# Two-layer transformer trunk: gated delta-rule mixer, forgetting attention, feed-forward blocks

A Trainium2 kernel in Tile, and a series of changes to it. Each change is traced through the code, then its result is given.

Python generators append instructions as `Item` objects to a plan that models engine times, and `ordered` then regroups them and fixes the order in which they are issued. Each weight unit lands in a `wf` tile and is split into a high and a low F32R part (`wh`, `wl` for most units), and `product` sums three matmuls per contraction step into a PSUM bank. In the first layer, `recurrence` carries the state `S` of each of the eight heads through four chunks of 128 tokens, using the PSUM tags `sm` and `ob` and small SBUF tags such as `rhs`, `y`, `S`, `ms` and `junk`. The generators wait for one another by named signals and for PSUM slots by entries such as `"#ob"`. Tile adds the semaphores and makes a tile's first write wait for a free slot of its tag.

## The inputs

The reference program's inputs, by name, type and shape:

~~~text
x: float32 [1, 512, 1024]
pre_mix_norm: float32 [2, 1024]
post_mix_norm: float32 [2, 1024]
pre_ffn_norm: float32 [2, 1024]
post_ffn_norm: float32 [2, 1024]
w_ffn_in: float32 [2, 1024, 5632]
w_ffn_out: float32 [2, 2816, 1024]
gdn_w_in: float32 [1, 1024, 4112]
gdn_conv: float32 [1, 4, 3072]
gdn_a_log: float32 [1, 8]
gdn_dt_bias: float32 [1, 8]
gdn_out_norm: float32 [1, 128]
gdn_w_out: float32 [1, 1024, 1024]
kv_norm: float32 [1024]
w_kv: float32 [1024, 2064]
b_forget: float32 [16]
fox_w_q: float32 [1, 1024, 1024]
fox_w_o: float32 [1, 1024, 1024]
~~~

## The kernel

This version passes the check below. Parts that the changes do not touch are left out, as marked.

~~~python
from contextlib import ExitStack
import numpy as np
import concourse.bass as bass
import concourse.tile as tile
from concourse import mybir
from concourse._compat import with_exitstack
from concourse.tensor_handle import DRamTensorHandle, PSumTensorHandle, SBTensorHandle
F32 = mybir.dt.float32
F32R = mybir.dt.float32r
BF16 = mybir.dt.bfloat16
AF = mybir.ActivationFunctionType
ALU = mybir.AluOpType
AX = mybir.AxisListType
P = 128
T = 512
D = 1024
KT = D // P
NC = T // P
GH = 8
FH = 16
DFF = 2816
FT = DFF // P
EPS = 1e-6
NEG = -1e30
ORDERED = {mybir.EngineType.PE, mybir.EngineType.DVE, mybir.EngineType.Activation, mybir.EngineType.Pool,
           mybir.EngineType.SP}
SLACK = 0.1
NEVER = 1e9
class Tile:
    def __init__(self, tag, index, pool, shape, dt, name, kw):
        self.tag, self.index, self.name, self.tile = tag, index, name, None
        self.before, self.last, self.cells, self.uses, self.first = None, None, {}, [], None
        space = str(pool.space)
        handle = PSumTensorHandle if bass.MemoryType.PSUM in space else DRamTensorHandle if bass.MemoryType.DRAM in space else SBTensorHandle
        self.proto = handle(name, shape, dt).ap()
        self.make = lambda: pool.tile(shape, dt, name=name, **kw)
    def real(self):
        if self.tile is None:
            self.tile = self.make()
        return self.tile
class View:
    def __init__(self, tensor, steps, proto):
        self.tensor, self.steps, self.proto = tensor, steps, proto
    def __getattr__(self, name):
# ... lines 45 to 47 left out
    def __getitem__(self, key):
        return View(self.tensor, (*self.steps, ("__getitem__", (key,), {})), self.proto[key])
# ... lines 50 to 66 left out
CELLS = {}
class Item:
    def __init__(self, eng, call, op, args, kw, plan):
        self.eng, self.call, self.op, self.args, self.kw = eng, call, op, args, kw
        self.on = "SP" if op == "dma_start" else eng
        self.busy, self.late, self.shares, self.outs, self.ins, self.grid = plan.noted
        self.step = plan.step
    def issue(self):
        real = lambda v: v.real() if isinstance(v, View) else v
        self.call(*[real(v) for v in self.args], **{k: real(v) for k, v in self.kw.items()})
class Group:
    def __init__(self, index, item):
        self.index, self.on, self.items, self.busy = index, item.on, [item], item.busy
        self.late, self.shares, self.grid = item.late, item.shares, item.grid
        self.before, self.after = {}, {}
def change(old, new):
    if None in (old, new) or old == new:
        return 0.0
    return 0.09 if new[0] and not old[0] else 0.05 if old[1:] != new[1:] else 0.0
class Plan:
    def __init__(self):
        self.free = dict.fromkeys(("PE", "DVE", "ACT", "POOL", "SP"), 0.0)
        self.written, self.read = {}, {}
        self.base, self.tags, self.bufs, self.held = {}, {}, {}, set()
        self.shared, self.finish, self.grid = [], 0.0, None
        self.items, self.step = [], 0
    def now(self):
        return self.free["PE"]
    def idle_until(self, t):
        self.free["PE"] = max(self.free["PE"], t)
    def engine(self, eng, name):
# ... lines 98 to 100 left out
                def emit(*args, **kw):
                    plan.note(name, op, args, kw)
                    plan.items.append(Item(name, getattr(eng, op), op, args, kw, plan))
                return emit
        return Planned()
    def tile(self, tag, bufs, pool, shape, dt, name):
        names = self.tags.setdefault(tag or name, [])
        self.bufs[tag or name] = bufs
# ... lines 109 to 121 left out
    def parts(ap):
# ... lines 123 to 125 left out
        return range(lo // P, hi // P + 1)
    def hold(self, t, on=True):
        (self.held.add if on else self.held.discard)(t.tensor.name)
    def drop(self, t):
        self.read[t.tensor.name] = {0: 0.0}
    def slot(self, tag):
# ... lines 132 to 135 left out
        old = names[-bufs].name
        if not self.read.get(old) or old in self.held:
            return NEVER
        return max(v for d in (self.written, self.read) for v in d.get(old, {}).values())
    def ready(self, *aps):
        t = 0.0
        for ap in aps:
            name = ap.tensor.name
            d = self.written.get(name, {})
            t = max([t, self.base.get(name, 0.0)] + [d.get(i, 0.0) for i in self.parts(ap)])
        return t
    def cost(self, eng, op, out, ins, kw):
        n = 1
        for d in out.shape[1:]:
            n *= d
        psum = any(bass.MemoryType.PSUM in str(a.space) for a in ins)
        if eng == "SP" or op == "dma_start":
            return n * 4 * out.shape[0] / 380e3, 2.0 if eng == "SP" else 5.0
        if eng == "PE":
            w = ins[0]
            rows, cols = w.shape[0], out.shape[0]
            if w.dtype == F32R:
                t = max(0.109, n / 2400 + 0.0135)
            elif w.dtype == BF16:
                t = n / 2400 + 0.01
            elif op == "transpose":
                t = 0.109
            elif rows <= 32:
                t = 0.026
            elif rows <= 64:
                t = 0.117
            elif cols == 64:
                t = 0.112 * n / P
            elif cols == 32:
                t = 0.03
            else:
                t = 2 * max(0.111, n / 1200)
            self.grid = (w.dtype == F32R, rows <= 32, rows <= 64, cols <= 64)
            return t, 0.2
        if eng == "ACT":
            m = 1
            for d in ins[0].shape[1:]:
                m *= d
            t = (m + (172 if psum else 224)) / 1200
            if not isinstance(kw.get("scale", 1.0), float):
                t += 0.09
            if kw.get("accum_out") is not None:
                t += 0.19
            return t, 0.06
        if eng == "POOL":
            if op == "memset":
                return 0.1 + n / 960, 0.06
# ... lines 188 to 241 left out
def groups_of(items):
# ... lines 243 to 254 left out
        def after(other, lat):
            if other is not g:
                follow[other] = max(follow.get(other, -1.0), lat)
# ... lines 258 to 295 left out
    return groups
def listed(groups, key, backward=False):
    fore, aft = ("after", "before") if backward else ("before", "after")
    need = {g: len(getattr(g, fore)) for g in groups}
    est = dict.fromkeys(groups, 0.0)
    engines = ("PE", "DVE", "ACT", "POOL", "SP")
    avail = {e: [] for e in engines}
    for g in groups:
        if not need[g]:
            avail[g.on].append(g)
    free = dict.fromkeys(engines, 0.0)
    start, shared, grid = {}, [], None
    while True:
        best = None
        for e in engines:
            if avail[e]:
                at = max(free[e], min(est[g] for g in avail[e]))
                if best is None or at < best[0]:
                    best = (at, e)
        if best is None:
            break
        at, e = best
        can = [g for g in avail[e] if est[g] <= at + 1e-9]
        g = min(can, key=lambda g: (key[g], g.index))
        if e == "PE" and g.grid != grid:
            same = [o for o in can if o.grid == grid and key[o] < key[g] + STAY]
            if same:
                g = min(same, key=lambda g: (key[g], g.index))
        avail[e].remove(g)
        if g.shares:
            for a, b in shared:
                if a < at + g.busy and b > at:
                    at = b
        start[g] = at
        end = at + g.busy
        if g.grid is not None:
            end += change(g.grid, grid) if backward else change(grid, g.grid)
            grid = g.grid
        free[e] = end
        if g.shares:
            shared = sorted([x for x in shared if x[1] > best[0] - 1] + [(at, end)])
        for o, lat in getattr(g, aft).items():
            need[o] -= 1
            est[o] = max(est[o], at if lat < -1 else end + lat)
            if not need[o]:
                avail[o.on].append(o)
    assert len(start) == len(groups)
    return start
def ordered(items):
    groups = groups_of(items)
    key = {g: g.index for g in groups}
    best = None
    for _ in range(ROUNDS):
        start = listed(groups, key)
        span = max(start[g] + g.busy for g in groups)
        if best is None or span < best[0]:
            best = (span, start)
        LOG.append(span)
        back = listed(groups, {g: -(start[g] + g.busy) for g in groups}, True)
        key = {g: -(back[g] + g.busy) for g in groups}
    start = best[1]
    return sorted(groups, key=lambda g: (start[g], g.index)), start
ROUNDS = 4
STAY = 0.0
LOG = []
@with_exitstack
def trunk(
    ctx: ExitStack,
    tc: tile.TileContext,
    xT: bass.AP,
    gains: bass.AP,
    cst: bass.AP,
    conv: bass.AP,
    heads: bass.AP,
    w_small: bass.AP,
    w_gdn: bass.AP,
    w_gdn_out: bass.AP,
# ... lines 373 to 381 left out
):
    nc = tc.nc
    plan = Plan()
    PE, DVE, ACT, POOL, SP = (
# ... lines 386 to 388 left out
    def pool(name, bufs=1, **kw):
        return ctx.enter_context(tc.tile_pool(name=name, bufs=bufs, **kw))
# ... lines 391 to 400 left out
    def nm(s):
        counter[0] += 1
        return f"{s}_{counter[0]}"
    def t2(tag, bufs, dt=F32, p=None):
        return plan.tile(tag, bufs, (p or kpool), [P, T], dt, nm(tag))
    def a_tile():
        return t2("a", 8, p=apool)
    def w_tile():
        return t2("w", 8)
    def h_pair(dt=F32R):
        return plan.tile("h", 8, hpool, [P, 2, T], dt, nm("h"))
    def b_pair(dt=F32R):
        return plan.tile("b", 23, bpool, [P, 2, T], dt, nm("b"))
    def small(shape, tag, bufs, dt=F32):
        return plan.tile(tag, bufs, spool, shape, dt, nm(tag))
    def bank(tag, bufs):
        return plan.tile(tag, bufs, psum, [P, T], F32, nm(tag))
    def prj():
        return bank("prj", 3)
    def mid():
        return bank("mid", 2)
    def sm():
        return bank("sm", 2)
    def obank():
        return bank("ob", 1)
    def f(ap):
        return ap.bitcast(F32)
    def ck(c, n=P):
        return slice(c * n, (c + 1) * n)
    cst_sb = plan.tile(None, 1, const, [P, 2, P], F32, "cst_sb")
# ... lines 431 to 433 left out
    gains_sb = plan.tile(None, 1, const, [P, gains.shape[1]], F32, "gains_sb")
    heads_sb = plan.tile(None, 1, const, [P, 32], F32, "heads_sb")
    conv_sb = plan.tile(None, 1, const, [P, 24, 4], F32, "conv_sb")
    def gain(i, kt):
        return gains_sb[:, i * KT + kt : i * KT + kt + 1]
    PRE_MIX, POST_MIX, PRE_FFN, POST_FFN, KVN = 0, 2, 4, 6, 8
    onorm = gains_sb[:, 9 * KT : 9 * KT + 1]
    identb = plan.tile(None, 1, const, [P, P], BF16, "identb")
    negb = plan.tile(None, 1, const, [P, P], BF16, "negb")
    negq = plan.tile(None, 1, const, [P, P], BF16, "negq")
    SLR = plan.tile(None, 1, const, [P, P], F32R, "SLR")
    ones = plan.tile(None, 1, const, [P, P], F32, "ones")
    mhalf = plan.tile(None, 1, const, [P, NC], F32, "mhalf")
    phalf = plan.tile(None, 1, const, [P, NC], F32, "phalf")
    junk0 = plan.tile(None, 1, const, [P, 1], F32, "junk0")
# ... lines 449 to 451 left out
    def signal(name, after=0.0):
        signals[name] = max(plan.now(), current[0][5], plan.finish)
    def spawn(gen, prio=0.0):
        tasks.append([prio, len(tasks), plan.now(), gen, (), 0.0])
# ... lines 456 to 501 left out
    def land(pieces=1):
        i = len(landed)
        src, n, _, cols, _, _ = seq[i]
        t = plan.tile("wf", 4, wpool, [P, KT, P], F32, nm("wf"))
        landed.append(t)
        step = n // pieces
        return [lambda k=k: SP.dma_start(out=t[:, k : k + step, :cols], in_=src[:, k : k + step])
                for k in range(0, n, step)]
    def halve(pieces=1, act=ACT, dve=None):
        i = len(ready)
        _, n, eng, cols, thin, ahead = seq[i]
        t = landed[i]
        if ahead:
            hi, lo = (b_pair().rearrange("p a (b c) -> p (a b) c", c=P) for _ in range(2))
        else:
            hi = plan.tile("wh", 4, wpool, [P, KT, P], F32R, nm("wh"))
            ring.append(i)
        if ahead:
            ready.append((hi, lo))
        elif not thin:
            lo = plan.tile("wl", 4, wpool, [P, KT, P], F32R, nm("wl"))
            ready.append((hi[:, :, :cols], lo[:, :, :cols]))
        else:
            lo = hi[:, :, cols:]
            ready.append(hi[:, :, : 2 * cols])
        landed[i] = None
        left[i] = n * T
        index[hi.tensor.name] = i
        step = n // pieces
        def piece(k):
            a, h, l = (w[:, k : k + step, :cols] for w in (t, hi, lo))
            act.activation(h, a, AF.Copy)
            (dve or eng).tensor_tensor(out=l, in0=a, in1=f(h), op=ALU.subtract)
        return [lambda k=k: piece(k) for k in range(0, n, step)]
    left = {}
    ring = []
    def landing():
        while len(landed) < min(used[0] + 5 + AHEAD, len(ready) + 4, len(seq)):
            for go in land():
                go()
# ... lines 542 to 550 left out
    def halver():
        while len(ready) < len(seq):
            i = len(ready)
            if seq[i][5]:
                yield ("#b",)
            elif len(ring) > 3:
                yield (f"left{ring[-4]}",)
            yield (lambda: 0.0 if used[0] >= i else min(plan.free["DVE"], plan.free["POOL"]) - 0.4,)
            if len(ready) == i:
                next_halves()
    def calm(x=0.3):
        return lambda: plan.free["DVE"] - x
    def unit():
        i = used[0]
        used[0] += 1
        while len(ready) <= i:
            next_halves()
        landing()
        return ready[i]
# ... lines 570 to 574 left out
    MM = 0.216
    def product(ps, w, k, xp, first, last, tok=slice(0, T)):
        hi, lo = w
        PE.matmul(ps, lhsT=hi[:, k], rhs=xp[:, 0, tok], start=first, stop=False)
        PE.matmul(ps, lhsT=lo[:, k], rhs=xp[:, 0, tok], start=False, stop=False)
        PE.matmul(ps, lhsT=hi[:, k], rhs=xp[:, 1, tok], start=False, stop=last)
        spent(hi, tok.stop - tok.start)
    def thin_product(ps, w, k, xp):
        for i in range(2):
            PE.matmul(ps[0:32], lhsT=w[:, k], rhs=xp[:, i], start=k == 0 and i == 0, stop=k == KT - 1 and i == 1)
        spent(w, T)
    def products(ps, w, h, n=KT, first=True, last=True, tok=slice(0, T)):
        for k in range(n):
            yield (max(plan.base[ps.tensor.name], plan.ready(w[0][:, k], w[1][:, k], h[k][:, 0, tok], h[k][:, 1, tok])),)
            product(ps, w, k, h[k], first and k == 0, last and k == n - 1, tok)
    def split(pair, src):
        ACT.activation(pair[:, 0], src, AF.Copy)
        DVE.tensor_tensor(out=pair[:, 1], in0=src, in1=f(pair[:, 0]), op=ALU.subtract)
    HALF = (slice(0, T // 2), slice(T // 2, T))
    def accumulate(acc, src, k, tok, act=ACT, dve=DVE):
        sq = w_tile() if k else acc
        act.activation(sq[:, tok], src, AF.Square)
        if k:
            dve.tensor_tensor(out=acc[:, tok], in0=acc[:, tok], in1=sq[:, tok], op=ALU.add)
    def token_sums(ps, src, chunks):
        for c in chunks:
            for b in range(4):
                PE.matmul(ps[ck(b, 32), c : c + 1], lhsT=src[:, c * P + b * 32 : c * P + b * 32 + 32],
                          rhs=ones[:, 0:1], start=True, stop=True)
    def token_rsqrt(acc, tok, r, use):
        cs = range(tok.start // P, tok.stop // P)
        sl = slice(cs[0], cs[-1] + 1)
        yield ("#sm", plan.ready(acc[:, tok]))
        ps = sm()
        token_sums(ps, acc, cs)
        m = small([P, NC], "tokr", 4)
        DVE.tensor_scalar(out=m[:, sl], in0=ps[:, sl], scalar1=1.0 / D, scalar2=EPS, op0=ALU.mult, op1=ALU.add)
        POOL.tensor_tensor(out=r[:, sl], in0=m[:, sl], in1=mhalf[:, sl], op=ALU.pow)
        yield ("done", "#mid")
        ps = mid()
        for c in cs:
            PE.transpose(ps[:, ck(c)], r[:, c : c + 1].broadcast_to([P, P]), ident)
        use(ps[:, tok])
    def halves_of(x, k, sets, hs, tok, act=ACT, dve=DVE):
        for (g, _), h in zip(sets, hs):
            hi, lo, src = h[k][:, 0, tok], h[k][:, 1, tok], x[k][:, tok]
            act.activation(hi, src, AF.Copy, scale=gain(g, k))
            dve.scalar_tensor_tensor(out=lo, in0=src, scalar=gain(g, k), in1=f(hi), op0=ALU.mult, op1=ALU.subtract)
    class Norm:
        def __init__(self, name, sets):
            self.name, self.sets = name, sets
            self.h = [[alloc() for _ in range(KT)] for _, alloc in sets]
            self.acc, self.rs, self.r = w_tile(), w_tile(), small([P, NC], "tokn", 2)
        def factor(self, i, tok):
            def use(ps):
                ACT.activation(self.rs[:, tok], ps, AF.Copy)
            yield from token_rsqrt(self.acc, tok, self.r, use)
            signal(f"{self.name}.rs{i}")
    def boundary(i, x, mix, acc, g, norm):
        tok = HALF[i]
        r = small([P, NC], "tokp", 2)
        banks = []
        yield from token_rsqrt(acc, tok, r, banks.append)
        plan.hold(banks[0])
        for k in range(KT + 1):
            yield (calm(),)
            if k < KT:
                m, xk = mix[k][:, tok], x[k][:, tok]
                DVE.scalar_tensor_tensor(out=m, in0=m, scalar=gain(g, k), in1=banks[0], op0=ALU.mult, op1=ALU.mult)
                (POOL if k % 4 else DVE).tensor_tensor(out=xk, in0=m, in1=xk, op=ALU.add)
            if k > 0:
                halves_of(x, k - 1, norm.sets[:1], norm.h[:1], tok, ACT, DVE)
                signal(f"{norm.name}.h{i}.{k - 1}", 0.5)
        plan.hold(banks[0], False)
        if i == 1:
            for j in range(2):
                spawn(statistics(j, x, norm), -2)
# ... lines 652 to 663 left out
    def mix_tiles():
        pairs = [b_pair(F32) for _ in range(KT // 2)]
        return [pairs[o // 2][:, o % 2] for o in range(KT)]
    def parts(n):
        return [range(k, min(k + KT, n)) for k in range(0, n, KT)]
    def out_products(ops, g, wait, x, norm_of, mix=None):
# ... lines 670 to 696 left out
        for o in range(early, KT - TAIL):
            yield ("#ob",) if wait and o == early else ("#prj",)
            ps = obank() if wait and o == early else prj()
            for r in parts(nk):
                yield from products(ps, unit(), ops[r[0] :], len(r), r[0] == 0, r[-1] == nk - 1)
# ... lines 702 to 713 left out
    TAIL = 3
    AHEAD = 3
    def add(w, eng, n=KT, cols=P, thin=False, ahead=False):
        seq.append((w, n, eng, cols, thin, ahead))
    def out_units(w, k0, nk, eng, tail=True):
        def one(o, e=None):
            for r in parts(nk):
                add(w[o][:, k0 + r[0] : k0 + r[-1] + 1], e or eng(), len(r))
        for o in range(KT - TAIL if tail else KT):
            one(o)
        if tail:
            for o in range(KT - TAIL, KT):
                one(o, DVE)
    def first_units(norm):
        ws = []
        yield ("#ob",)
        pss = [obank()]
        for _ in range(2):
            yield ("#prj",)
            pss.append(prj())
        for i, tok in enumerate(HALF):
            for group in ((0, 1), (2,)):
                for k in range(KT):
                    yield (f"{norm.name}.h{i}.{k}",)
                    for j in group:
                        if len(ws) <= j:
                            ws.append(unit())
                        product(pss[j][:, tok], ws[j], k, norm.h[0][k], k == 0, k == KT - 1, tok)
        return set_aside(pss)
    def set_aside(pss):
        raw = [b_pair(F32) for _ in range((len(pss) + 1) // 2)]
        raw = [raw[i // 2][:, i % 2] for i in range(len(pss))]
        for t, ps in zip(raw, pss):
            ACT.activation(t, ps, AF.Copy)
        return raw
    def softplus_parts(dst, src, tmp, act=ACT, dve=DVE):
        relu, e, z, z2 = (tmp() for _ in range(4))
        dve.tensor_scalar(out=relu, in0=src, scalar1=0.0, scalar2=None, op0=ALU.max)
        dve.scalar_tensor_tensor(out=e, in0=relu, scalar=-2.0, in1=src, op0=ALU.mult, op1=ALU.add)
        act.activation(e, e, AF.Exp)
        dve.tensor_scalar(out=z, in0=e, scalar1=2.0, scalar2=None, op0=ALU.add)
# ... lines 755 to 761 left out
        dve.scalar_tensor_tensor(out=dst, in0=e, scalar=2.0, in1=relu, op0=ALU.mult, op1=ALU.add)
    def token_logits(ps, norm, dst, n=2):
        rows = w_tile()
        m = n * 16
        DVE.tensor_tensor(out=rows[0:m], in0=ps[0:m], in1=norm.rs[0:m], op=ALU.mult)
        yield ("done", "#sm")
        ps = sm()
        for c in range(NC):
            PE.transpose(ps[:, ck(c, m)], rows[0:m, ck(c)], ident[0:m, 0:m])
        part = ps[:, 0 : NC * m].rearrange("p (c i h) -> p c i h", i=n, h=16)
        DVE.tensor_copy(dst, part[:, :, 0])
        if n == 2:
            DVE.tensor_tensor(out=dst, in0=part[:, :, 1], in1=dst, op=ALU.add)
    def sc(name, dt=F32):
        return plan.tile(None, 1, const, [P, NC, GH], dt, name)
    beta, g, eG, eGn, egl, w_t, u_t, q_t = (sc(n) for n in ("beta", "g", "eG", "eGn", "egl", "w_t", "u_t", "q_t"))
    ghl = plan.tile(None, 1, const, [P, 2, NC, GH], F32R, "ghl")
    EG, KA, og = [], [], [None] * GH
    diag = []
    def blocks():
        return b_pair(F32).rearrange("p a (b c) -> p (a b) c", c=32)
    def gates(ps, n0):
        yield ("n0.rs0",)
        ba = small([P, NC, 16], "ba", 1)
        yield from token_logits(ps, n0, ba)
        ealog = small([P, GH], "ealog", 1)
        ACT.activation(ealog, heads_sb[:, 0:8], AF.Exp)
        ta = small([P, NC, GH], "sp", 5)
        DVE.tensor_tensor(
            out=ta, in0=ba[:, :, 8:16], in1=heads_sb[:, 8:16].unsqueeze(1).broadcast_to([P, NC, GH]), op=ALU.add
        )
        softplus_parts(g, ta, lambda: small([P, NC, GH], "sp", 5), ACT, DVE)
        DVE.scalar_tensor_tensor(
            out=g, in0=g, scalar=-1.0, in1=ealog.unsqueeze(1).broadcast_to([P, NC, GH]), op0=ALU.mult, op1=ALU.mult
        )
        DVE.tensor_copy(ghl[:, 0], g)
        DVE.tensor_tensor(out=ghl[:, 1], in0=g, in1=f(ghl[:, 0]), op=ALU.subtract)
        ACT.activation(beta, ba[:, :, 0:8], AF.Exp, scale=-1.0)
        DVE.tensor_scalar(out=beta, in0=beta, scalar1=1.0, scalar2=None, op0=ALU.add)
        DVE.reciprocal(out=beta, in_=beta)
        signal("g")
        yield ("done", "#sm")
        gflat = g.rearrange("p c h -> p (c h)")
        ps = sm()
        PE.matmul(ps[:, 0:32], lhsT=U, rhs=gflat, start=True, stop=True)
        PE.matmul(ps[:, 32:64], lhsT=ones, rhs=gflat, start=True, stop=True)
        ACT.activation(eG.rearrange("p c h -> p (c h)"), ps[:, 0:32], AF.Exp)
        DVE.tensor_scalar(out=eGn, in0=eG, scalar1=-1.0, scalar2=None, op0=ALU.mult)
        ACT.activation(egl.rearrange("p c h -> p (c h)"), ps[:, 32:64], AF.Exp)
        Ub = U.unsqueeze(1).unsqueeze(1).broadcast_to([P, 2, NC, P])
        def steps(hd):
            u2 = b_pair()
            DVE.tensor_tensor(
                out=u2.rearrange("p i (c t) -> p i c t", t=P), in0=Ub,
                in1=f(ghl)[:, :, :, hd : hd + 1].broadcast_to([P, 2, NC, P]), op=ALU.mult,
            )
            return u2
        u2 = [steps(0), steps(1)]
        for hd in range(GH):
            if hd % 2 == 0:
                EG.append(b_pair(F32))
            yield ("#mid", plan.ready(u2[hd]))
            ps = mid()
            PE.matmul(ps, lhsT=SLR, rhs=u2[hd][:, 0], start=True, stop=False)
            PE.matmul(ps, lhsT=SLR, rhs=u2[hd][:, 1], start=False, stop=False)
            PE.matmul(ps, lhsT=identb, rhs=negb.unsqueeze(1).broadcast_to([P, NC, P]), start=False, stop=True)
            ACT.activation(EG[hd // 2][:, hd % 2], ps, AF.Exp)
            if hd + 2 < GH:
                u2.append(steps(hd + 2))
        signal("E")
    def conv_taps(ps, rs, i, dst):
        raw = ps
        if rs is not None:
# ... lines 835 to 846 left out
    def k_post(hd, ps, rs):
        kT = KA[hd // 2][0][:, hd % 2]
        AT = KA[hd // 2][1][:, hd % 2]
# ... lines 850 to 911 left out
    def merge(q, Td):
# ... lines 913 to 923 left out
        X = w_tile().rearrange("p (g s) -> p g s", s=64)
        ps = mid().rearrange("p (g s) -> p g s", s=64)
        for g8 in range(8):
            for p0 in (0, 64):
                PE.matmul(ps[p0 + 32 : p0 + 64, g8, 0:32], lhsT=AT2[p0 : p0 + 32, g8, p0 + 32 : p0 + 64],
                          rhs=tn[p0 : p0 + 32, g8, 0:32], start=True, stop=True)
        for p0 in (0, 64):
            DVE.tensor_copy(X[p0 + 32 : p0 + 64, :, 0:32], ps[p0 + 32 : p0 + 64, :, 0:32])
        yield ("done", "#mid")
        ps = mid().rearrange("p (g s) -> p g s", s=64)
        for g8 in range(8):
            for p0 in (0, 64):
                PE.matmul(ps[p0 : p0 + 32, g8, 0:32], lhsT=X[p0 + 32 : p0 + 64, g8, 0:32],
                          rhs=AT2[p0 + 32 : p0 + 64, g8, p0 + 32 : p0 + 64], start=True, stop=True)
            PE.matmul(ps[32:64, g8, 0:32], lhsT=AT2[32:64, g8, 32:64], rhs=X[32:64, g8, 0:32], start=True, stop=True)
        for p0 in (0, 64):
            ACT.activation(AT2[p0 : p0 + 32, :, p0 + 32 : p0 + 64], ps[p0 : p0 + 32, :, 0:32], AF.Copy, scale=-1.0)
        ACT.activation(tn[32:64, :, 0:32], ps[32:64, :, 0:32], AF.Copy, scale=-1.0)
        yield ("done", "#mid")
        ps = mid().rearrange("p (g s) -> p g s", s=64)
        for g8 in range(8):
            PE.matmul(ps[64:128, g8], lhsT=AT2[0:64, g8, 64:128], rhs=tn[0:64, g8], start=True, stop=True)
        X = w_tile().rearrange("p (g s) -> p g s", s=64)
        DVE.tensor_copy(X[64:128], ps[64:128])
        yield ("done", "#mid")
        ps = mid().rearrange("p (g s) -> p g s", s=64)
        for g8 in range(8):
            PE.matmul(ps[0:64, g8], lhsT=X[64:128, g8], rhs=AT2[64:128, g8, 64:128], start=True, stop=True)
        ACT.activation(AT2[0:64, :, 64:128], ps[0:64], AF.Copy, scale=-1.0)
        signal(f"T{q}")
    Q, V, Z = {}, {}, []
    def q_post(hd, ps, rs):
        kT, E = KA[hd // 2][0][:, hd % 2], EG[hd // 2][:, hd % 2]
        pq = b_pair(F32)
        qT, PT = pq[:, 0], pq[:, 1]
        Q[hd] = (qT, PT)
        yield (calm(),)
        yield from conv_taps(ps, rs, hd, qT)
        ACT.activation(qT, qT, AF.Silu)
        yield ("#a",)
        sq = a_tile()
        ACT.activation(sq, qT, AF.Square)
        yield (plan.ready(qT), "#mid")
        ps = mid()
        for c in range(NC):
            PE.matmul(ps[:, ck(c)], lhsT=kT[:, ck(c)], rhs=qT[:, ck(c)], start=True, stop=True)
        DVE.tensor_tensor(out=PT, in0=ps, in1=E, op=ALU.mult)
        yield (plan.ready(sq), "#sm")
        ps = sm()
        token_sums(ps, sq, range(NC))
        DVE.tensor_scalar(
            out=q_t[:, :, hd], in0=ps[:, 0:NC], scalar1=EPS * P, scalar2=EPS * EPS * P, op0=ALU.mult, op1=ALU.add
        )
        signal(f"q{hd}")
    def v_post(hd, ps, rs):
        yield (calm(), "#a")
        vT = a_tile()
# ... lines 981 to 987 left out
        for c in range(NC):
            ACT.activation(vu[:, ck(c)], ps[:, ck(c)], AF.Copy, scale=u_t[:, c, hd : hd + 1])
        V[hd] = vu
        signal(f"v{hd}", 2.0)
    def z_post(hd, ps, rs):
        if hd % 2 == 0:
            Z.append(b_pair(F32))
        zs = Z[hd // 2][:, hd % 2]
        if rs is not None:
            DVE.tensor_tensor(out=zs, in0=ps, in1=rs, op=ALU.mult)
            plan.hold(ps, False)
        yield ("E",)
        ACT.activation(zs, ps if rs is None else zs, AF.Silu)
        plan.hold(ps, False)
        signal(f"z{hd}", 2.0)
    def recurrence(hd):
        kT, AT, E = KA[hd // 2][0][:, hd % 2], KA[hd // 2][1][:, hd % 2], EG[hd // 2][:, hd % 2]
        yield (f"T{hd // 2}", f"q{hd}", f"v{hd}") + ((f"s{hd - 2}",) if hd > 1 else ()) + ("#mid",)
        qT, PT = Q[hd]
        vu = V[hd]
        ps = mid()
        for c in range(NC - 1):
            PE.transpose(ps[:, ck(c)], kT[:, ck(c)], ident)
        kd = w_tile()
        for c in range(NC - 1):
            DVE.tensor_scalar(
                out=kd[:, ck(c)], in0=ps[:, ck(c)], scalar1=E[:, c * P + P - 1 : c * P + P], scalar2=None, op0=ALU.mult
            )
        ms = small([P, NC], "ms", 3)
        junk = small([P, P], "junk", 2)
        o = w_tile()
        S = None
        for c in range(NC):
            rhs = vu[:, ck(c)]
            if S is not None:
                yield (plan.ready(S), "#sm", "#ob")
                ps = sm()
                PE.matmul(ps[:, :P], lhsT=kT[:, ck(c)], rhs=S, start=True, stop=True)
                rhs = small([P, P], "rhs", 3)
                DVE.scalar_tensor_tensor(
                    out=rhs, in0=ps[:, :P], scalar=eGn[:, c, hd : hd + 1], in1=vu[:, ck(c)], op0=ALU.mult, op1=ALU.add
                )
                ps = obank()
                PE.matmul(ps[:, :P], lhsT=qT[:, ck(c)], rhs=S, start=True, stop=True)
                ACT.activation(o[:, ck(c)], ps[:, :P], AF.Copy, scale=eG[:, c, hd : hd + 1])
            yield (plan.ready(rhs), "#sm")
            ps = sm()
            PE.matmul(ps[:, :P], lhsT=AT[:, ck(c)], rhs=rhs, start=True, stop=True)
            y = small([P, P], "y", 3)
            ACT.activation(y, ps[:, :P], AF.Copy, scale=w_t[:, c, hd : hd + 1])
            yield (plan.ready(y), "#sm", "#ob")
            if c < NC - 1:
                ps = sm()
                PE.matmul(ps[:, :P], lhsT=kd[:, ck(c)], rhs=y, start=True, stop=True)
                S2 = small([P, P], "S", 5)
                if S is None:
                    DVE.tensor_copy(S2, ps[:, :P])
                else:
                    DVE.scalar_tensor_tensor(
                        out=S2, in0=S, scalar=egl[:, c, hd : hd + 1], in1=ps[:, :P], op0=ALU.mult, op1=ALU.add
                    )
            ps = obank()
            PE.matmul(ps[:, :P], lhsT=PT[:, ck(c)], rhs=y, start=True, stop=True)
            if S is None:
                DVE.tensor_copy(o[:, ck(c)], ps[:, :P])
            else:
                DVE.tensor_tensor(out=o[:, ck(c)], in0=ps[:, :P], in1=o[:, ck(c)], op=ALU.add)
            ACT.activation(junk, o[:, ck(c)], AF.Square, accum_out=ms[:, c : c + 1])
            S = S2
        signal(f"s{hd}")
        DVE.scalar_tensor_tensor(
            out=ms, in0=ms, scalar=1.0 / P, in1=q_t[:, :, hd], op0=ALU.mult, op1=ALU.add
        )
        fo = small([P, NC], "fo", 2)
# ... lines 1062 to 1076 left out
    def ffn_main(x, layer, norm, norm_of=None):
# ... lines 1078 to 1097 left out
        for j in range(len(raw), 2 * (F1 if norm_of else FT)):
            yield ("#prj",)
            ps = prj()
            yield from products(ps, unit(), h)
            if j < len(raw) + 2 and signals.get(wait, 1e9) > plan.now():
                todo.append((j, *set_aside([ps])))
                continue
# ... lines 1105 to 1133 left out
    def last_products(ops, x):
# ... lines 1135 to 1139 left out
        spawn(turned(x, xt), -1)
        def sums(c, ps):
            t = small([P, 1], "ss", 4)
            ACT.activation(w_tile(), ps, AF.Square, accum_out=t)
            return t
# ... lines 1145 to 1183 left out
    spf = plan.tile(None, 1, const, [P, NC, FH], F32, "spf")
# ... lines 1185 to 1187 left out
    def forget(ps, norm):
# ... lines 1189 to 1209 left out
        crow[0] = plan.tile(None, 1, dram, [FH, 2, T], F32, "crow")
        SP.dma_start(out=crow[0], in_=f(rows[0:FH]))
        signal("crow")
    HEAD = (slice(0, 64), slice(64, 128))
# ... lines 1214 to 1224 left out
    QZ, KL = [], []
    def fk_post(pr, ps, rs):
        kf = w_tile()
        DVE.tensor_tensor(out=kf, in0=ps, in1=rs, op=ALU.mult)
# ... lines 1229 to 1238 left out
        signal(f"fk{pr}", 4.0)
    def fq_post(pr, ps, rs):
        qf = w_tile()
        DVE.scalar_tensor_tensor(out=qf, in0=ps, scalar=0.125, in1=rs, op0=ALU.mult, op1=ALU.mult)
# ... lines 1243 to 1294 left out
    def values(pr, i, pp, o_ps):
# ... lines 1296 to 1313 left out
        for b in range(i + 1):
            for j in range(2):
                PE.matmul(o_ps[0][64 * j : 64 * j + 64, ck(i)], lhsT=vt[b][:, v0 + 64 * j : v0 + 64 * j + 64],
                          rhs=pT[:, j, ck(b)], start=b == 0, stop=b == i)
        signal(f"av{pr}.{i}")
        if i == 0:
            op = b_pair()
            split(op, o_ps[0])
            oT[pr] = op
            signal(f"av{pr}", 1.2)
            signal(f"oT{pr}", 2.0)
    phase = [0]
    def eng():
        phase[0] += 1
        return POOL if phase[0] % 3 == 0 else DVE
    def eng_mix():
        phase[0] += 1
        return DVE if phase[0] % 3 == 0 else POOL
    GDN_ORDER = [("k", i) for i in range(5)] + [("z", 0), ("k", 5), ("z", 1), ("k", 6), ("z", 2), ("k", 7)]
    GDN_ORDER += [("z", i) for i in range(3, GH)]
    for hd in range(GH):
        GDN_ORDER += [("q", hd), ("v", hd)]
    for kind, hd in GDN_ORDER:
        add(w_gdn["qkvz".index(kind) * GH + hd], DVE)
        if (kind, hd) == ("k", 0):
            add(w_small[0], DVE, cols=16, thin=True)
    out_units(w_gdn_out, 0, KT, eng)
    def ffn_units(layer):
        if layer:
            for j in range(2 * FT):
                add(w_ffn_in[layer, j], DVE, ahead=j < AHEAD)
            for u in range(FT):
                add(w_down[u], DVE)
            return
        for i in range(2):
            for j in range(2 * F1 * i, 2 * (FT if i else F1)):
                add(w_ffn_in[layer, j], DVE if j < 4 else eng(), ahead=j < AHEAD)
            out_units(w_ffn_out[layer], F1 * i, FT - F1 if i else F1, eng, i == 1)
    ffn_units(0)
    for pr in range(FH // 2):
        add(w_q[pr], DVE if pr < 6 else eng_mix(), ahead=pr < AHEAD)
    add(w_small[1], DVE, cols=16, thin=True)
    for half in range(2):
        for pr in range(4 * half, 4 * half + 4):
# ... lines 1358 to 1363 left out
    def main():
        ACT.dma_start(out=gains_sb, in_=gains)
        x0 = [a_tile() for _ in range(KT)]
        for t in x0:
            plan.hold(t)
        loads = [lambda k=k: SP.dma_start(out=x0[k], in_=xT[:, k]) for k in range(KT)]
        first, logits, second = land(2), land(), land()
        for go in (loads[0], first[0], loads[1], first[1], loads[2], *logits, *loads[3:], *second):
            go()
        ACT.dma_start(out=cst_sb, in_=cst[:, 0:2])
        ACT.dma_start(out=cst_w[:, 0 : 3 * P].rearrange("p (a b) -> p a b", b=P), in_=cst[:, 2:5])
        ACT.dma_start(out=heads_sb, in_=heads)
        ACT.dma_start(out=conv_sb, in_=conv)
        DVE.memset(ones, 1.0)
        DVE.memset(mhalf, -0.5)
        DVE.memset(phalf, 0.5)
        ACT.activation(junk0, phalf[:, 0:1], AF.Exp)
        warm = mid()
        for _ in range(11):
            PE.matmul(warm[:, 0:P], lhsT=ones, rhs=ones, start=True, stop=True)
        plan.drop(warm)
        n0 = Norm("n0", [(PRE_MIX, b_pair)])
        hs = [h_pair() for _ in range(KT)]
        full = slice(0, T)
        first, logits = halve(2, ACT, DVE), halve(1, ACT, DVE)
        for k in range(KT + 2):
            if k < KT:
                halves_of(x0, k, n0.sets, n0.h, full, ACT, DVE)
            if k < 2:
                first[k]()
            else:
                accumulate(n0.acc, x0[k - 2], k - 2, full, ACT, DVE)
            if k == 2:
                logits[0]()
        DVE.tensor_copy(identb, ident)
        DVE.tensor_copy(negb, negm)
        DVE.tensor_copy(negq, future)
        DVE.tensor_copy(SLR, SL)
        def first_factor():
            yield from n0.factor(0, full)
        spawn(halver(), 5)
        def scaled_halves():
            yield ("n0.rs0",)
            t = []
            for k in range(KT + 1):
                yield (calm(0.8),)
                if k < KT:
                    t.append(w_tile())
                    DVE.scalar_tensor_tensor(
                        out=t[k], in0=x0[k], scalar=gain(PRE_MIX, k), in1=n0.rs, op0=ALU.mult, op1=ALU.mult)
                    plan.hold(x0[k], False)
                    ACT.activation(hs[k][:, 0], t[k], AF.Copy)
                if k > 0:
                    DVE.tensor_tensor(out=hs[k - 1][:, 1], in0=t[k - 1], in1=f(hs[k - 1][:, 0]), op=ALU.subtract)
            signal("n0.s")
        def operand():
            return (hs, None) if signals.get("n0.s", NEVER) <= plan.now() + 1.0 else (n0.h[0], n0.rs)
        spawn(first_factor(), -4)
        spawn(scaled_halves(), -2.8)
        diag.append(blocks())
        h = n0.h[0]
        spawn(inverse(), -2.5)
        for kind, hd in GDN_ORDER:
            if kind == "k" and hd % 2 == 0:
                KA.append((b_pair(F32), b_pair(F32)))
            if kind in "qv" and hd >= 3:
                yield (f"s{hd - 3}",)
            yield ("#prj",)
            ps = prj()
            op, rs = operand()
            if (kind, hd) == ("k", 0):
                yield ("#prj",)
                ws, pb = [unit(), unit()], prj()
                for k in range(KT):
                    product(ps, ws[0], k, h[k], k == 0, k == KT - 1)
                    thin_product(pb, ws[1], k, h[k])
                    yield (plan.ready(h[min(k + 1, KT - 1)][:, 1]),)
                spawn(gates(pb, n0), -3)
            else:
                yield from products(ps, unit(), op)
            plan.hold(ps)
            spawn(dict(q=q_post, k=k_post, v=v_post, z=z_post)[kind](hd, ps, rs), -2)
            if kind == "v":
                spawn(recurrence(hd), -3)
        x = []
        def reload():
            for k in range(KT):
                t = a_tile()
                ACT.dma_start(out=t, in_=xT[:, k])
                x.append(t)
        yield tuple(f"og{i}" for i in range(GH - 1))
        def get_x():
            if not x:
# ... lines 1457 to 1503 left out
def layout(x, pre_mix_norm, post_mix_norm, pre_ffn_norm, post_ffn_norm, w_ffn_in, w_ffn_out, gdn_w_in, gdn_conv,
           gdn_a_log, gdn_dt_bias, gdn_out_norm, gdn_w_out, kv_norm, w_kv, b_forget, fox_w_q, fox_w_o):
    c = np.ascontiguousarray
    def cols(w):
        k, m = w.shape
        return c(w.reshape(k // P, P, m // P, P).transpose(2, 1, 0, 3))
    def parts(v):
        return v.reshape(-1, P).T
    def rep(v):
        return np.broadcast_to(v[None], (P, v.shape[0]))
# ... lines 1514 to 1540 left out
def program(arrays):
    import concourse.bacc as bacc
    nc = bacc.Bacc("TRN2", target_bir_lowering=False, num_devices=1, dynamic_dma_scratch_size=2048)
    args = [
        nc.dram_tensor(f"in_{n}_dram", a.shape, mybir.dt.from_np(a.dtype), kind="ExternalInput").ap()
        for n, a in arrays.items()
    ]
    args.append(nc.dram_tensor("out_0_dram", (P, NC, D), F32, kind="ExternalOutput").ap())
# ... lines 1549 to 1559 left out
~~~

## The check

Each version is built for the chip and then run in the instruction-level simulator with its race detector on. The run must end, and the outputs must be finite and agree with the reference within bounds. A version can fail by a data race (a PSUM bank conflict among them), a semaphore race, a deadlock, NaN or inf, wrong values, a read of memory that it has not written, or a refusal by the build. The simulator fills memory that was never written with NaN and refuses most reads of bytes that still belong to an earlier tile. Tile gives a tile its slot at its first write; tiles of one tag take their slots in the order in which the code first writes them, while other ready work may be reordered; a deadlock over slots is found when the kernel is built.

## Change 1, to the kernel above

~~~diff
--- before.py
+++ after.py
@@ -166,8 +166,6 @@
                 t = 0.117
             elif cols == 64:
                 t = 0.112 * n / P
-            elif cols == 32:
-                t = 0.03
             else:
                 t = 2 * max(0.111, n / 1200)
             self.grid = (w.dtype == F32R, rows <= 32, rows <= 64, cols <= 64)
@@ -354,6 +352,8 @@
         back = listed(groups, {g: -(start[g] + g.busy) for g in groups}, True)
         key = {g: -(back[g] + g.busy) for g in groups}
     start = best[1]
+    global SCH
+    SCH=(groups,start)
     return sorted(groups, key=lambda g: (start[g], g.index)), start
 ROUNDS = 4
 STAY = 0.0
@@ -598,9 +598,7 @@
             dve.tensor_tensor(out=acc[:, tok], in0=acc[:, tok], in1=sq[:, tok], op=ALU.add)
     def token_sums(ps, src, chunks):
         for c in chunks:
-            for b in range(4):
-                PE.matmul(ps[ck(b, 32), c : c + 1], lhsT=src[:, c * P + b * 32 : c * P + b * 32 + 32],
-                          rhs=ones[:, 0:1], start=True, stop=True)
+            PE.matmul(ps[:, c : c + 1], lhsT=src[:, ck(c)], rhs=ones[:, 0:1], start=True, stop=True)
     def token_rsqrt(acc, tok, r, use):
         cs = range(tok.start // P, tok.stop // P)
         sl = slice(cs[0], cs[-1] + 1)
@@ -783,7 +781,7 @@
     def gates(ps, n0):
         yield ("n0.rs0",)
         ba = small([P, NC, 16], "ba", 1)
-        yield from token_logits(ps, n0, ba)
+        yield from token_logits(ps, n0, ba, 1)
         ealog = small([P, GH], "ealog", 1)
         ACT.activation(ealog, heads_sb[:, 0:8], AF.Exp)
         ta = small([P, NC, GH], "sp", 5)
@@ -1336,7 +1334,7 @@
     for kind, hd in GDN_ORDER:
         add(w_gdn["qkvz".index(kind) * GH + hd], DVE)
         if (kind, hd) == ("k", 0):
-            add(w_small[0], DVE, cols=16, thin=True)
+            add(w_small[0], DVE, cols=16)
     out_units(w_gdn_out, 0, KT, eng)
     def ffn_units(layer):
         if layer:
@@ -1436,7 +1434,7 @@
                 ws, pb = [unit(), unit()], prj()
                 for k in range(KT):
                     product(ps, ws[0], k, h[k], k == 0, k == KT - 1)
-                    thin_product(pb, ws[1], k, h[k])
+                    product(pb[:16], ws[1], k, h[k], k == 0, k == KT - 1)
                     yield (plan.ready(h[min(k + 1, KT - 1)][:, 1]),)
                 spawn(gates(pb, n0), -3)
             else:
~~~

This change makes `token_sums` issue one matmul per chunk, moves `w_small[0]` from `thin_product` to `product` on `pb[:16]`, passes 1 to `token_logits` in `gates`, drops a `cost` branch and stores `SCH`. Two things are to be checked: whether `token_logits` reads only rows of `pb` that `product` writes, and whether the `wh` and `wl` tiles taken for `w_small[0]` are released in the order `halver` expects.

Each of the three matmuls in `product` writes 16 rows and 512 columns of `pb[:16]`. `start` is set only on the first matmul at `k == 0` and `stop` only on the third at `k == KT - 1`, so eight trips leave the full three-term sum in rows 0 to 15. With `n` equal to 1, `m = n * 16` is 16: the multiply reads `ps[0:m]`, the four transposes use `ident[0:m, 0:m]` and fill columns 0 to 63, and `part` views those 64. The branch `if n == 2:` is skipped, so no row from 16 up is read.

Without `thin`, `halve` takes one `wh` and one `wl` tile, appends the unit to `ring` and sets `left[i] = n * T`, which is 8 × 512 = 4096. `product` calls `spent(hi, tok.stop - tok.start)` with 512 in each of eight trips, after the reads of both parts. The count is met, and `wl` has its last read in the same trip as `wh`, so the one `left` signal that `halver` awaits covers both four-slot tags.

Verdict: it passes the check.

Result: the version passed the check.

## Change 2, on top of change 1

~~~diff
--- before.py
+++ after.py
@@ -1012,7 +1012,7 @@
                 out=kd[:, ck(c)], in0=ps[:, ck(c)], scalar1=E[:, c * P + P - 1 : c * P + P], scalar2=None, op0=ALU.mult
             )
         ms = small([P, NC], "ms", 3)
-        junk = small([P, P], "junk", 2)
+        junk = small([P, P], "junk", 1)
         o = w_tile()
         S = None
         for c in range(NC):
~~~

This change reduces the `junk` tag in `recurrence` from two slots to one. Two things are to be checked: whether the last write to one head's `junk` comes before the first write to the next head's in the emitted order, and whether the `Square` activations still deliver each `ms` column through `accum_out` without any instruction depending on the contents of `junk`.

The first `yield` in `recurrence` asks for `s{hd - 2}`, and both heads of a pair wait on the same `T{hd // 2}`, so two neighbouring heads can be open together. Each makes one `junk` tile and writes it in four `Square` activations, chunks 0 to 3, with yields between them. The heads' chunks interleave, and the later head's first `Square` is emitted before the earlier head's last. At that point the earlier `junk` holds the only slot, 1 of 1.

`accum_out=ms[:, c : c + 1]` fills one column per chunk, and no printed instruction reads `junk`. That place holds: shared bytes would spoil no value, yet the write still needs a slot.

The circle closes on ACT, whose instructions are issued in the order that `ordered` fixed. Behind the waiting `Square` stand the Copy that empties `obank()` into `o` and the Copy in `halve` that reads a `wf` tile. The one `ob` slot stays full, PE stops at the next `obank()` product, the earlier head never reaches its chunk 3 `Square`, and its `junk` is never released.

Verdict: it deadlocks.

Result: the version deadlocked.

~~~text
DeadlockException: Deadlock detected!
Tile wf_395_1847 (needed by I-1848, InstDMACopy from kernel.py::76) is waiting for a slot of tag 'wf' of pool 'weights' (bufs=4); all of that tag's slots are held by wf_252_1480, wf_267_1543, wf_277_1684, wf_370_1717.
Tile junk_309_1793 (needed by I-1795, InstActivation from kernel.py::76) is waiting for a slot of tag 'junk' of pool 'small' (bufs=1); all of that tag's slots are held by junk_302_1760.
Tile ob_336_1823 (needed by I-1824, InstMatmult from kernel.py::76) is waiting for a slot of tag 'ob' of pool 'psum' (bufs=1); all of that tag's slots are held by ob_331_1809.
If the tiles on a line above must be live at the same time, raise bufs= for their tag or give some of them another tag.
  line 1553, in kernel: nc = program(arrays)
  line 1547, in program: with tile.TileContext(nc) as tc:
~~~

## Change 3, to the kernel above

~~~diff
--- before.py
+++ after.py
@@ -1336,7 +1336,7 @@
     for kind, hd in GDN_ORDER:
         add(w_gdn["qkvz".index(kind) * GH + hd], DVE)
         if (kind, hd) == ("k", 0):
-            add(w_small[0], DVE, cols=16, thin=True)
+            add(w_small[0], DVE, cols=16)
     out_units(w_gdn_out, 0, KT, eng)
     def ffn_units(layer):
         if layer:
@@ -1436,7 +1436,7 @@
                 ws, pb = [unit(), unit()], prj()
                 for k in range(KT):
                     product(ps, ws[0], k, h[k], k == 0, k == KT - 1)
-                    thin_product(pb, ws[1], k, h[k])
+                    product(pb[:16], ws[1], k, h[k], k == 0, k == KT - 1)
                     yield (plan.ready(h[min(k + 1, KT - 1)][:, 1]),)
                 spawn(gates(pb, n0), -3)
             else:
~~~

This change prepares `w_small[0]` as separate high and low tiles and replaces `thin_product` with three-term `product` calls into `pb[:16]`. Two things are to be checked: whether the `wh` and `wl` slots taken for `w_small[0]` are released as `halver` expects, and whether every row of `pb` that `token_logits` reads, as `gates` calls it, has been written.

`halve` without `thin` takes one `wh` and one `wl` tile for `w_small[0]`, appends the unit to `ring`, and sets `left[i]` to 8 × 512 = 4096. `product` calls `spent` with 512 in each of its eight trips, after both `hi` and `lo` have been read, so 4096 is met. One `left` signal covers the two four-slot tags, and the slots are released as `halver` expects.

`product(pb[:16], ws[1], k, h[k], k == 0, k == KT - 1)` writes rows 0 to 15 of the fresh bank `pb`, and no other line writes it before `spawn(gates(pb, n0), -3)`. `gates` calls `token_logits(ps, n0, ba)`, where `n=2` is the default and `m = n * 16` is 32. Its first instruction multiplies `ps[0:m]` by `norm.rs[0:m]`, so it reads rows 0 to 31 of that `prj` bank.

Rows 16 to 31 were filled by `thin_product` from the low part of the weights and are now unwritten. The read covers 16 written and 16 unwritten rows. These rows are no padding either, because `part[:, :, 1]` is added into `dst`.

Verdict: it reads memory that it has not written, or goes out of bounds.

Result: the version read memory that it had not written, or went out of bounds.

~~~text
RuntimeError: Attempt to read data for psum tensor prj_57_173 (id: 3) accessed memory that's partially uninitialized
~~~

## Change 4, to the kernel above

~~~diff
--- before.py
+++ after.py
@@ -1013,8 +1013,8 @@
             DVE.tensor_scalar(
                 out=kd[:, ck(c)], in0=ps[:, ck(c)], scalar1=E[:, c * P + P - 1 : c * P + P], scalar2=None, op0=ALU.mult
             )
-        ms = small([P, NC], "ms", 3)
-        junk = small([P, P], "junk", 2)
+        ms = small([P, NC], "ms", 2)
+        junk = small([P, P], "junk", 1)
         o = w_tile()
         S = None
         for c in range(NC):
~~~

This change reduces `ms` in `recurrence` from three slots to two and `junk` from two slots to one. Two things are to be checked: whether each `ms` has had its last read by the time its slot is needed for a later head, and whether all of one head's writes to `junk` come before the next head's first write to it.

Heads 0 and 1 wait for no `s` signal and share `T0`; later heads wait for `s{hd - 2}`. Two heads can therefore be open at once, with one `ms` each. The update of a finished head's `ms` comes straight after its signal, with no yield between. Two open heads find two `ms` slots, and this count does not stop the later one.

`junk` is written by four `Square` activations in each head, one per chunk, with yields between chunks, so its slot is held from chunk 0 to chunk 3. While the earlier head is suspended between chunks, the later head's chunk 0 is placed, and its `Square` asks for a second `junk` when the tag has one slot.

ACT now stands still, because its instructions are issued in the order that `ordered` fixed. The Copy from `obank()` into `o` and the Copies that read `wf` tiles queue behind that `Square`. `ob` has one slot and it stays taken, so the next `obank()` matmul cannot be placed. The earlier head's chunk 3 `Square` depends on those products, so `junk` is never given back.

Verdict: it deadlocks.

Result: the version deadlocked.

~~~text
DeadlockException: Deadlock detected!
Tile wf_409_2007 (needed by I-2008, InstDMACopy from kernel.py::76) is waiting for a slot of tag 'wf' of pool 'weights' (bufs=4); all of that tag's slots are held by wf_259_1633, wf_273_1841, wf_368_1853, wf_393_1923.
Tile junk_309_1958 (needed by I-1960, InstActivation from kernel.py::76) is waiting for a slot of tag 'junk' of pool 'small' (bufs=1); all of that tag's slots are held by junk_302_1930.
Tile ob_334_1988 (needed by I-1989, InstMatmult from kernel.py::76) is waiting for a slot of tag 'ob' of pool 'psum' (bufs=1); all of that tag's slots are held by ob_329_1974.
If the tiles on a line above must be live at the same time, raise bufs= for their tag or give some of them another tag.
  line 1555, in kernel: nc = program(arrays)
  line 1549, in program: with tile.TileContext(nc) as tc:
~~~
